# Re-planned arena: four-tile rings for the residual and normalised rows, and earlier loading of the first expert weights

A Trainium2 kernel in raw Bass, reviewed for correctness before it was run.

## The reference

~~~python
import jax, jax.numpy as jnp
from jax import lax
import numpy as np
D_MODEL = 1024
BATCH = 1
SEQ = 1024
DEPTH = 1
D_MIX = D_MODEL
HEAD_DIM = 64
CONV_WIDTH = (D_MIX * 3) // 8
FOURIER_WIDTH = D_MIX // 4
SGU_WIDTH = D_MIX - CONV_WIDTH - FOURIER_WIDTH
CONV_HEADS = CONV_WIDTH // HEAD_DIM
FOURIER_GROUPS = FOURIER_WIDTH // HEAD_DIM
SGU_HEADS = SGU_WIDTH // HEAD_DIM
W_IN_COLS = 2 * CONV_WIDTH + FOURIER_WIDTH + 2 * SGU_WIDTH
CONV_KSIZE = 31
SGU_CHUNK = 128
N_EXPERTS = 64
N_EXPERT_GROUPS = 8
EXPERTS_PER_GROUP = N_EXPERTS // N_EXPERT_GROUPS
TOP_K = 2
D_FF_EXPERT = D_MODEL // 2
EXPERT_BLOCK = 128
N_MOD = 6
EPS = 1e-6
kernel_name = "hybrid_conv_fourier_sgu_grouped_moe_encoder"
def rmsnorm(x, g):
    xf = x.astype(jnp.float32)
    y = xf * lax.rsqrt(jnp.mean(xf * xf, axis=-1, keepdims=True) + EPS)
    return (y * g.astype(jnp.float32)).astype(x.dtype)
def layernorm(x, g, b):
    xf = x.astype(jnp.float32)
    mu = jnp.mean(xf, axis=-1, keepdims=True)
    var = jnp.mean(jnp.square(xf - mu), axis=-1, keepdims=True)
    y = (xf - mu) * lax.rsqrt(var + EPS)
    return (y * g.astype(jnp.float32) + b.astype(jnp.float32)).astype(x.dtype)
def conv_module(za, conv_w, conv_b, gn_g, gn_b):
    a, g = jnp.split(za, 2, axis=-1)
    h = a * jax.nn.sigmoid(g)
    h = lax.conv_general_dilated(
        h, conv_w.reshape(CONV_KSIZE, 1, CONV_WIDTH).astype(h.dtype),
        window_strides=(1,), padding=[(CONV_KSIZE // 2, CONV_KSIZE // 2)],
        dimension_numbers=("NWC", "WIO", "NWC"),
        feature_group_count=CONV_WIDTH) + conv_b
    Bsz, S, _ = h.shape
    hg = h.reshape(Bsz, S, CONV_HEADS, HEAD_DIM)
    hg = layernorm(hg, jnp.ones((HEAD_DIM,), jnp.float32), jnp.zeros((HEAD_DIM,), jnp.float32))
    h = hg.reshape(Bsz, S, CONV_WIDTH) * gn_g + gn_b
    return jax.nn.silu(h)
def fourier_mix(zb):
    Bsz, S, _ = zb.shape
    xg = zb.reshape(Bsz, S, FOURIER_GROUPS, HEAD_DIM).astype(jnp.float32)
    f = jnp.fft.fftn(xg, axes=(1, 3), norm="ortho").real
    return f.reshape(Bsz, S, FOURIER_WIDTH).astype(zb.dtype)
def spatial_gating(zc, ln_g, ln_b, w_s, b_s):
    z = jax.nn.gelu(zc)
    u, v = jnp.split(z, 2, axis=-1)
    v = layernorm(v, ln_g, ln_b)
    Bsz, S, _ = v.shape
    vc = v.reshape(Bsz, S // SGU_CHUNK, SGU_CHUNK, SGU_HEADS, HEAD_DIM)
    vs = jnp.einsum("hpq,bnqhd->bnphd", w_s, vc) + b_s.T[:, :, None]
    return u * vs.reshape(Bsz, S, SGU_WIDTH)
def token_mixer(h, w_in, w_out, conv_w, conv_b, gn_g, gn_b, ln_g, ln_b, w_s, b_s):
    z = h @ w_in
    za = z[..., :2 * CONV_WIDTH]
    zb = z[..., 2 * CONV_WIDTH:2 * CONV_WIDTH + FOURIER_WIDTH]
    zc = z[..., 2 * CONV_WIDTH + FOURIER_WIDTH:]
    ya = conv_module(za, conv_w, conv_b, gn_g, gn_b)
    yb = fourier_mix(zb)
    yc = spatial_gating(zc, ln_g, ln_b, w_s, b_s)
    return jnp.concatenate([ya, yb, yc], axis=-1) @ w_out
def moe(h, router_w, router_b, w1, w3, w2):
    Bsz, S, D = h.shape
    N = Bsz * S
    M = N * TOP_K
    xt = h.reshape(N, D)
    probs = jax.nn.softmax((xt @ router_w).astype(jnp.float32), axis=-1)
    sel = probs + router_b.astype(jnp.float32)
    sel_g = sel.reshape(N, N_EXPERT_GROUPS, EXPERTS_PER_GROUP)
    gscore = jnp.sum(lax.top_k(sel_g, TOP_K)[0], axis=-1)
    gidx = jnp.argmax(gscore, axis=-1)
    in_grp = jnp.take_along_axis(sel_g, gidx[:, None, None], axis=1)[:, 0]
    _, local = lax.top_k(in_grp, TOP_K)
    eidx = gidx[:, None] * EXPERTS_PER_GROUP + local
    gw = jnp.take_along_axis(probs, eidx, axis=1)
    gw = gw / jnp.sum(gw, axis=-1, keepdims=True)
    e_flat = eidx.reshape(M).astype(jnp.int32)
    tok = jnp.arange(M, dtype=jnp.int32) // TOP_K
    w_flat = gw.reshape(M)
    order = jnp.argsort(e_flat)
    e_s, t_s, w_s = e_flat[order], tok[order], w_flat[order]
    counts = jnp.bincount(e_flat, length=N_EXPERTS).astype(jnp.int32)
    starts = jnp.cumsum(counts) - counts
    pcounts = (counts + EXPERT_BLOCK - 1) // EXPERT_BLOCK * EXPERT_BLOCK
    pends = jnp.cumsum(pcounts)
    pstarts = pends - pcounts
    dest = pstarts[e_s] + (jnp.arange(M, dtype=jnp.int32) - starts[e_s])
    n_blocks = (M + N_EXPERTS * (EXPERT_BLOCK - 1) + EXPERT_BLOCK - 1) // EXPERT_BLOCK
    xp = jnp.zeros((n_blocks * EXPERT_BLOCK, D), h.dtype).at[dest].set(xt[t_s])
    blk_start = jnp.arange(n_blocks, dtype=jnp.int32) * EXPERT_BLOCK
    blk_e = jnp.minimum(jnp.searchsorted(pends, blk_start, side="right"), N_EXPERTS - 1)
    def expert_block(args):
        xb, e = args
        return (jax.nn.silu(xb @ w1[e]) * (xb @ w3[e])) @ w2[e]
    yp = lax.map(expert_block, (xp.reshape(n_blocks, EXPERT_BLOCK, D), blk_e))
    yp = yp.reshape(n_blocks * EXPERT_BLOCK, D)
    contrib = (yp[dest] * w_s[:, None]).astype(h.dtype)
    y = jnp.zeros((N, D), h.dtype).at[t_s].add(contrib)
    return y.reshape(Bsz, S, D)
def setup_inputs(seed: int = 0) -> dict:
    key = jax.random.key(seed)
    ks = jax.random.split(key, 24)
    f32 = jnp.float32
    nrm = lambda k, shape, s: jax.random.normal(k, shape, f32) * s
    return {
        "x": nrm(ks[0], (BATCH, SEQ, D_MODEL), 1.0),
        "c": nrm(ks[1], (BATCH, D_MODEL), 1.0),
        "ln1_g": 1.0 + nrm(ks[2], (DEPTH, D_MODEL), 0.02),
        "ln2_g": 1.0 + nrm(ks[3], (DEPTH, D_MODEL), 0.02),
        "w_ada": nrm(ks[4], (DEPTH, D_MODEL, N_MOD * D_MODEL), 0.5 * D_MODEL ** -0.5),
        "b_ada": nrm(ks[5], (DEPTH, N_MOD * D_MODEL), 0.02),
        "w_in": nrm(ks[6], (DEPTH, D_MODEL, W_IN_COLS), D_MODEL ** -0.5),
        "w_out": nrm(ks[7], (DEPTH, D_MIX, D_MODEL), D_MIX ** -0.5),
        "conv_w": nrm(ks[8], (DEPTH, CONV_KSIZE, CONV_WIDTH), CONV_KSIZE ** -0.5),
        "conv_b": nrm(ks[9], (DEPTH, CONV_WIDTH), 0.02),
        "conv_gn_g": 1.0 + nrm(ks[10], (DEPTH, CONV_WIDTH), 0.02),
        "conv_gn_b": nrm(ks[11], (DEPTH, CONV_WIDTH), 0.02),
        "sgu_ln_g": 1.0 + nrm(ks[12], (DEPTH, SGU_WIDTH), 0.02),
        "sgu_ln_b": nrm(ks[13], (DEPTH, SGU_WIDTH), 0.02),
        "sgu_w": nrm(ks[14], (DEPTH, SGU_HEADS, SGU_CHUNK, SGU_CHUNK), SGU_CHUNK ** -0.5),
        "sgu_b": 1.0 + nrm(ks[15], (DEPTH, SGU_HEADS, SGU_CHUNK), 0.02),
        "router_w": nrm(ks[16], (D_MODEL, N_EXPERTS), D_MODEL ** -0.5),
        "router_b": nrm(ks[17], (N_EXPERTS,), 0.01),
        "exp_w1": nrm(ks[18], (DEPTH, N_EXPERTS, D_MODEL, D_FF_EXPERT), D_MODEL ** -0.5),
        "exp_w3": nrm(ks[19], (DEPTH, N_EXPERTS, D_MODEL, D_FF_EXPERT), D_MODEL ** -0.5),
        "exp_w2": nrm(ks[20], (DEPTH, N_EXPERTS, D_FF_EXPERT, D_MODEL), D_FF_EXPERT ** -0.5),
        "final_g": 1.0 + nrm(ks[21], (D_MODEL,), 0.02),
    }
def reference(x, c, ln1_g, ln2_g, w_ada, b_ada, w_in, w_out, conv_w, conv_b, conv_gn_g, conv_gn_b,
              sgu_ln_g, sgu_ln_b, sgu_w, sgu_b, router_w, router_b, exp_w1, exp_w3, exp_w2, final_g):
    c_act = jax.nn.silu(c)
    for l in range(DEPTH):
        mod = (c_act @ w_ada[l] + b_ada[l]).reshape(c.shape[0], N_MOD, D_MODEL)[:, :, None, :]
        shift1, scale1, gate1 = mod[:, 0], mod[:, 1], mod[:, 2]
        shift2, scale2, gate2 = mod[:, 3], mod[:, 4], mod[:, 5]
        h = rmsnorm(x, ln1_g[l]) * (1.0 + scale1) + shift1
        x = x + gate1 * token_mixer(h, w_in[l], w_out[l], conv_w[l], conv_b[l], conv_gn_g[l],
                                    conv_gn_b[l], sgu_ln_g[l], sgu_ln_b[l], sgu_w[l], sgu_b[l])
        h = rmsnorm(x, ln2_g[l]) * (1.0 + scale2) + shift2
        x = x + gate2 * moe(h, router_w, router_b, exp_w1[l], exp_w3[l], exp_w2[l])
    return rmsnorm(x, final_g)
_drawn_inputs = setup_inputs
def setup_inputs(seed=0):
    import zlib
    import numpy as np
    out = dict(_drawn_inputs(seed))
    spreads = {}
    factors = {'ln1_g': 2.895,
     'conv_b': 22.436,
     'conv_gn_g': 40.52,
     'conv_gn_b': 46.104,
     'sgu_ln_g': 21.15,
     'sgu_ln_b': 20.413,
     'sgu_b': 21.205,
     'final_g': 7.583,
     'ln2_g': 6.048}
    for name, (base, spread) in spreads.items():
        noise = np.random.default_rng([zlib.crc32(name.encode()), seed]).standard_normal(out[name].shape)
        drawn = base * np.exp(spread * noise) if base else spread * noise
        out[name] = __import__('jax').numpy.asarray(drawn.astype(out[name].dtype))
    for name, factor in factors.items():
        out[name] = (out[name] * factor).astype(out[name].dtype)
    return out
~~~

## The kernel before

This version passed the check below.

Parts that the change does not touch are left out, as marked.

~~~python
from contextlib import ExitStack
import concourse.bass as bass
from concourse import mybir
ALU = mybir.AluOpType
ACT = mybir.ActivationFunctionType
AX_X = mybir.AxisListType.X
F32 = mybir.dt.float32
I32 = mybir.dt.int32
P = 128
SEQ = 1024
D = 1024
TILES = SEQ // P
CH = D // P
HALF = 512
QUART = D // 4
CONV, FOUR, SGU = 384, 256, 384
TAPS = 31
PAD = TAPS // 2
PADW = SEQ + 2 * PAD
WIN = 2 * CONV + FOUR + 2 * SGU
EXPERTS, GROUPS, PER = 64, 8, 8
FF = 512
BLK = 32
SLOTS = 4
EXPERT_FLOATS = 3 * 4096
MAX_BLOCKS = EXPERTS + 2 * SEQ // BLK
EPS = 1e-6
BANKS = 8
EARLY = 4
AHEAD = 2
NEG = -3.0e38
C_ID, C_TRI, C_ONE, C_BD, C_DFT, C_EXC, C_INC, C_REV = 0, 128, 256, 384, 512, 768, 832, 896
C_GREV, C_THR, C_ALT, C_END = 960, 968, 1000, 1001
L_BLOCK, L_ROW, L_INDEX, L_QUARTER, L_REPEAT, L_END = 0, 128, 160, 168, 169, 297
RING = SLOTS * EXPERT_FLOATS
O_V = 0
O_PADH = O_V + 8 * SGU
O_WIN = O_PADH + 3 * PADW
O_WOUT = O_WIN + 8 * WIN - 8 * D
O_Y = O_WIN + 8 * WIN
O_D = O_Y + 8 * SEQ
O_H = O_D + 2 * 4096
O_SMALL = O_H + 8 * SEQ
assert EXPERT_FLOATS <= O_WOUT and O_WOUT + 8 * D <= O_Y and 2 * EXPERT_FLOATS <= O_Y + 8 * SEQ - 8 * HALF
def build(nc, x, c, ln1_g, ln2_g, w_ada, b_ada, w_in, w_out, conv_w, conv_b, conv_gn_g, conv_gn_b,
          sgu_ln_g, sgu_ln_b, sgu_w, sgu_b, router_w, router_b, exp_w1, exp_w3, exp_w2, final_g,
          consts, dft, out):
    ctx = ExitStack()
    with ctx:
        def sem(name):
            return ctx.enter_context(nc.semaphore(name))
        banks = ctx.enter_context(nc.psum_tensor("banks", [P, BANKS, HALF], F32))
        total = RING + 3360
        arena = ctx.enter_context(nc.sbuf_tensor("arena", [P, total], F32))
        table = ctx.enter_context(nc.sbuf_tensor("table", [1, EXPERTS + 1], I32))
        rows_at = ctx.enter_context(nc.sbuf_tensor("rows_at", [P, 3, 2 * TILES], I32))
        where = ctx.enter_context(nc.sbuf_tensor("where", [P, 1], I32))
        quarters = ctx.enter_context(nc.sbuf_tensor("quarters", [P, MAX_BLOCKS + 2], I32))
        mod_dram = nc.dram_tensor("mod_dram", [6 * D], F32)
        x2_dram = nc.dram_tensor("x2_dram", [SEQ, D], F32)
        xh_dram = nc.dram_tensor("xh_dram", [SEQ * 4, QUART], F32)
        ys_dram = nc.dram_tensor("ys_dram", [(MAX_BLOCKS + 1) * BLK, D], F32)
# ... lines 63 to 68 left out
                view = view.rearrange("p (a b) -> p a b", a=shape[0])
            if len(shape) == 3:
                view = view.rearrange("p (a b c) -> p a b c", a=shape[0], b=shape[1])
            return view
        v_t = at(O_V, TILES, SGU)
        pad_h = at(O_PADH, 3, PADW)
        squares = at(O_PADH, 6, HALF)
        w_in_s = at(O_WIN, CH, WIN)
        w_out_s = at(O_WOUT, CH, D)
        y_t = at(O_Y, CH, SEQ)
        x_t = at(O_Y, TILES, D)
        xt_four = y_t[:, 3:5, :]
        ada_s = at(O_D, 2, CH * HALF).rearrange("p a (c f) -> p a c f", c=CH)
        pq = at(O_WIN, TILES, 2 * 256).rearrange("p a (c f) -> p a c f", c=2)
        dft_s = at(O_D, 2, TILES, HALF)
        xr = at(O_D, TILES, D)
        h2_t = at(O_V, 2, CH, P)
        gate1 = at(O_V + 2 * D, D)
        gate1_b = at(O_V + 3 * D, D)
        h_t = at(O_H, CH, SEQ)
        x2 = at(O_H, TILES, D)
        used = {"mixing": O_SMALL, "kept": RING}
        most = {"mixing": RING, "kept": total}
        def small(*shape, life="mixing"):
            n = 1
            for s in shape:
                n *= s
            used[life] += n
            assert used[life] <= most[life], (life, used[life] - most[life])
            return at(used[life] - n, *shape)
        cst = small(C_END)
        tri, ones, bd = (cst[:, o:o + P] for o in (C_TRI, C_ONE, C_BD))
        ws_t = small(6, P)
        vec_rows = small(P)
        vecs = small(16)
        conv_t = small(3 * TAPS)
# ... lines 105 to 117 left out
        ident = small(P, life="kept")
        ab_jq = small(2, 2, 4, life="kept")
        ss, rstd = small(3, TILES, life="kept"), small(3, TILES, life="kept")
        eps = small(1, life="kept")
        gate_w = small(2, TILES, life="kept")
        scratch = small(D, life="kept")
        tmp_a, tmp_b, logit = (small(HALF, life="kept") for _ in range(3))
        gate2 = small(QUART, life="kept")
        xrow = tmp_a[:, 0:QUART]
        xrow_next = tmp_a[:, QUART:2 * QUART]
        xt_s = tmp_b[:, 0:QUART].rearrange("p (j q t) -> p j q t", j=2, q=4)
        y_s = logit[:, 0:QUART]
        ff_silu, ff, ff_t = scratch[:, 0:P], scratch[:, 256:256 + P], scratch[:, 512:512 + P]
        gate2_b = tmp_b[:, 0:QUART]
        late = tmp_a[:, 0:L_END]
        r0 = 8192
        prob, sel, sel2, hot1, hot2, cand, ranks, before = (at(r0 + i * HALF, HALF) for i in range(8))
        r1 = O_V
        best = tmp_b.rearrange("p (a g) -> p a g", a=8)
        tok = tmp_a[:, 304:368].rearrange("p (a t) -> p a t", a=8)
        cnt = at(r1 + 832, 4)
        nb_wide = at(r1 + 840, P)
        bounds = at(r1 + 968, 2, EXPERTS)
        in_block, in_row = at(r0, 2 * TILES, P), at(r0 + 2 * TILES * P, 2 * TILES, BLK)
        rows_list = at(r0 + 2 * TILES * (P + BLK), P)
        place = at(r1 + 1096, 2, 2 * TILES)
        def d_cols(vector):
            return vector.rearrange("(q p j) -> p q j", q=4, j=2)
        def d_tile(view):
            return view.rearrange("p (q j) -> p q j", q=4)
        def chunk(view, k):
            first = QUART * (k // 2) + k % 2
            return view[:, first:first - k % 2 + QUART:2]
        s_cst, s_vrows, s_convw, s_ws, s_small, s_c, s_cols = (sem(n) for n in (
            "consts_in", "vector_rows_in", "conv_w_in", "sgu_w_in", "sgu_b_in", "c_in", "columns_in"))
        s_x = [sem(f"x_in{i}") for i in range(2)]
        s_ada = [sem(f"ada_in{i}") for i in range(2)]
        s_win = [sem(f"w_in_in{i}") for i in range(4)]
        s_xr = [sem(f"x_again_in{i}") for i in range(TILES // 2)]
        s_dft, s_wout, s_gate1, s_gate2, s_rb = (sem(n) for n in (
            "dft_in", "w_out_in", "gate1_in", "gate2_in", "router_in"))
        filled, freed_a, freed_d = sem("bank_filled"), sem("bank_freed_by_act"), sem("bank_freed_by_dve")
        s_modout, s_modcols = sem("mod_rows_stored"), sem("mod_columns_in")
        s_eps, s_std, s_mv, s_vstd = (sem(n) for n in ("eps_ready", "deviations_ready", "v_variances", "v_deviations"))
        s_cact, s_cwide, s_ss, s_xhat, s_ab = (sem(n) for n in (
            "c_act_ready", "c_wide_ready", "squares_summed", "xhat_ready", "affine_ready"))
        s_zero, s_conv, s_gnsq, s_gnn, s_gn = (sem(n) for n in (
            "pad_zeroed", "conv_step", "centred_squared", "gn_scaled", "gn_ready"))
        s_vn, s_sg, s_x2, s_x2st, s_xhst = (sem(n) for n in (
            "v_ready", "gating_ready", "x2_ready", "x2_stored", "xhat_stored"))
        s_link = sem("dve_step")
        s_expin, s_exp, s_sums, s_wide, s_hot, s_late, s_tab, s_index = (sem(n) for n in (
            "logits_shifted", "exp_ready", "rank_inputs_ready", "counts_wide_ready", "places_ready",
            "late_constants_in", "table_ready", "index_list_ready"))
# ... lines 172 to 239 left out
        def _(sp):
            sp.dma_start(cst, consts[:, 0:C_END]).then_inc(s_cst, 16)
            sp.dma_start(ident, consts[:, C_ID:C_ID + P]).then_inc(s_cst, 16)
            sp.dma_start(c_col, c.rearrange("a (p c) -> p (a c)", c=CH)).then_inc(s_c, 16)
            for n in range(2):
# ... lines 245 to 248 left out
            sp.dma_start(x_t[:, 4:8, :], x.rearrange("(t p) d -> p t d", p=P)[:, 4:8, :]).then_inc(s_x[1], 16)
            for part, (f0, f1) in enumerate(((0, 2 * CONV), (2 * CONV, 1024), (1024 + SGU, WIN), (1024, 1024 + SGU))):
                for q in range(4):
                    sp.dma_start(w_in_s[:, 2 * q:2 * q + 2, f0:f1],
                                 w_in[q * QUART:(q + 1) * QUART, f0:f1].rearrange("(p j) f -> p j f", j=2)
                                 ).then_inc(s_win[part], 16)
                if part < 2:
                    for n in (4 + 2 * part, 5 + 2 * part):
                        ada_load(sp, n)
            for n in range(8, 12):
                ada_load(sp, n)
            sp.wait_ge(filled, index[("ada", 11)] + 1)
            sp.dma_start(dft_s, dft).then_inc(s_dft, 16)
            sp.wait_ge(filled, index[("u", 2, 1)] + 1)
            sp.dma_start(w_out_s, w_out.rearrange("(c p) d -> p c d", p=P)).then_inc(s_wout, 16)
            sp.wait_ge(filled, index[("U", 1)] + 1)
            for i in range(0, TILES, 2):
                sp.dma_start(xr[:, i:i + 2, :], x.rearrange("(t p) d -> p t d", p=P)[:, i:i + 2, :]).then_inc(s_xr[i // 2], 16)
            sp.wait_ge(s_modout, 64 * 8)
            sp.wait_ge(filled, index[("sg", 2, 1)] + 1)
            sp.dma_start(gate1, mod_dram.ap()[2 * D:3 * D].partition_broadcast(P)).then_inc(s_gate1, 16)
            sp.dma_start(gate1_b, b_ada[2 * D:3 * D].partition_broadcast(P)).then_inc(s_gate1, 16)
            def piece(e, slot, k):
                u, h = k // 2, k % 2
                if u < 2:
                    src = (exp_w1, exp_w3)[u][bass.ds(e, 1), h * 512:(h + 1) * 512, :].rearrange("e (q p j) f -> (e p) q (j f)", q=2, j=2)
                else:
                    src = exp_w2[bass.ds(e, 1), h * 256:(h + 1) * 256, :].rearrange("e (k p) d -> (e p) k d", k=2)
                sp.dma_start(at(slot * EXPERT_FLOATS + k * 2048, 2, D), src).then_inc(s_w[slot][k], 16)
            sp.wait_ge(s_gnn, 6)
            for k in range(2, 4):
                piece(0, 0, k)
            sp.wait_ge(freed_d, freed_at[index[("U", 1)]][1])
            sp.dma_start(late, consts[:, C_END:C_END + L_END]).then_inc(s_late, 16)
            def rows_out(i):
                sp.wait_ge(s_x2, 2 * i + 2)
                sp.dma_start(x2_dram.ap()[i * P:(i + 1) * P, :], x2[:, i, :]).then_inc(s_x2st, 16)
                sp.wait_ge(s_xhat, TILES + i + 1)
                sp.dma_start(xh_dram.ap()[4 * i * P:4 * (i + 1) * P, :].rearrange("(t q) c -> t (q c)", q=4), xr[:, i, :]).then_inc(s_xhst, 16)
            for i in range(TILES - 1):
                rows_out(i)
            sp.wait_ge(filled, index[("wo", TILES - 1, 1)] + 1)
            for k in range(6):
                piece(1, 1, k)
            rows_out(TILES - 1)
            sp.wait_ge(filled, index[("x2t", TILES - 1, 1)] + 1)
            sp.wait_ge(s_xhst, 16 * TILES)
            for k in range(6):
                piece(2, 2, k)
            sp.wait_ge(s_x2st, 16 * TILES)
            for k in range(4):
                piece(3, 3, k)
            sp.wait_ge(s_index, 1)
            for k in (0, 1, 4, 5):
                piece(0, 0, k)
            for k in range(4, 6):
                piece(3, 3, k)
            with sp.Fori(0, EXPERTS // SLOTS - 1) as r:
                for slot in range(SLOTS):
                    end = sp.value_load(table[0:1, bass.ds(r * SLOTS + (1 + slot), 1)], min_val=1, max_val=MAX_BLOCKS)
                    for k in range(6):
                        if k == 0:
                            sp.wait_ge(s_h13, end)
                        if k == 4:
                            sp.wait_ge(s_yp, end)
                        before, rounds = (slot, r + 2) if k >= AHEAD else ((slot - 1) % SLOTS, r + (2 if slot else 1))
                        sp.wait_ge(s_w[before][(k - AHEAD) % 6], rounds * 16)
                        piece(r * SLOTS + (SLOTS + slot), slot, k)
            end = sp.value_load(table[0:1, EXPERTS - SLOTS + 1:EXPERTS - SLOTS + 2], min_val=1, max_val=MAX_BLOCKS)
            sp.wait_ge(s_yp, end)
            sp.dma_start(at(0, TILES, D), x2_dram.ap().rearrange("(t p) d -> p t d", p=P)).then_inc(s_x2r, 16)
            sp.dma_start(at(8192, D), final_g.partition_broadcast(P)).then_inc(s_fg, 16)
            for i in range(TILES):
                sp.wait_ge(s_tout, i + 1)
                sp.dma_start(out[i * P:(i + 1) * P, :], at(3 * EXPERT_FLOATS + i * D, D)).then_inc(s_out, 16)
            sp.wait_ge(s_out, 16 * TILES)
        @block.gpsimd
        def _(pool):
# ... lines 327 to 332 left out
            for n, m in ((BSH1, 0), (BSC1, 1), (BSH2, 3), (BSC2, 4)):
                pool.dma_start(d_tile(col[:, n, :]), d_cols(b_ada[m * D:(m + 1) * D])).then_inc(s_cols, 16)
            for h in range(6):
                pool.dma_start(bs_b[64 * (h % 2):64 * (h % 2) + 64, h // 2, :], sgu_b[h, :].partition_broadcast(64)).then_inc(s_small, 16)
            for q in range(4):
                pool.dma_start(router_s[:, 2 * q:2 * q + 2, :], router_w[q * QUART:(q + 1) * QUART, :].rearrange("(p j) e -> p j e", j=2)
                               ).then_inc(s_rb, 16)
            pool.dma_start(router_bb, router_b.partition_broadcast(P)).then_inc(s_rb, 16)
            pool.memset(pad_h[:, :, 0:PAD], 0.0).then_inc(s_zero, 1)
            pool.memset(pad_h[:, :, PAD + SEQ:PADW], 0.0).then_inc(s_zero, 1)
            for n in range(4, 12):
                who, count = freed_at[index[("ada", n)]]
                pool.wait_ge(freed_a if who == "a" else freed_d, count)
                for q in range(4):
                    pool.dma_start(mod_dram.ap()[n * HALF + q * P:n * HALF + (q + 1) * P].rearrange("(a f) -> a f", a=1),
                                   mod_rows[32 * q:32 * q + 1, :]).then_inc(s_modout, 16)
            pool.wait_ge(s_modout, 64 * 8)
            for k, m in ((SH2, 3), (SC2, 4)):
                pool.dma_start(d_tile(col[:, k, :]), d_cols(mod_dram.ap()[m * D:(m + 1) * D])).then_inc(s_modcols, 16)
            pool.wait_ge(s_ss, TILES)
            pool.memset(scratch, 0.0).then_inc(s_zeros, 1)
            pool.wait_ge(s_zeros, 1)
            for n in range(EXPERTS * BLK, (MAX_BLOCKS + 1) * BLK, P):
                rows = min(P, (MAX_BLOCKS + 1) * BLK - n)
                pool.dma_start(ys_dram.ap()[n:n + rows, :], scratch[0:rows, :]).then_inc(s_yzero, 16)
            pool.wait_ge(freed_d, freed_at[index[("U", 1)]][1])
            for q in range(4):
                for dst, src in ((gate2, mod_dram.ap()), (gate2_b, b_ada)):
                    pool.dma_start(dst[32 * q:32 * q + 32, :],
                                   src[5 * D + q * QUART:5 * D + (q + 1) * QUART].partition_broadcast(32)).then_inc(s_gate2, 16)
            pool.wait_ge(s_index, 1)
            pool.wait_ge(s_xhst, 16 * TILES)
            def rows_in(n):
                pool.tensor_copy(where[:, 0:1], quarters[:, bass.ds(n, 1)]).then_inc(s_where, 1)
                pool.wait_ge(s_where, n + 1)
                pool.sem_inc(s_gathers, 1)
                pool.indirect_dma_start(out=xrow_next, out_offset=None, in_=xh_dram.ap(),
                                        in_offset=bass.IndirectOffsetOnAxis(ap=where[:, 0:1], axis=0)).then_inc(s_xrow, 16)
            rows_in(0)
            blocks = pool.value_load(table[0:1, EXPERTS:EXPERTS + 1], min_val=EXPERTS, max_val=MAX_BLOCKS)
# ... lines 373 to 383 left out
        def _(pe):
# ... lines 385 to 457 left out
            for g, entry in enumerate(order):
# ... lines 459 to 507 left out
                elif kind == "gm":
                    pe.wait_ge(s_conv, TAPS * (key[1] + 1))
                    pe.matmul(ps, bd, y_t[:, key[1], key[2] * HALF:(key[2] + 1) * HALF], start=True, stop=True).then_inc(filled, 1)
                elif kind == "gv":
                    n = 2 * key[1] + key[2]
# ... lines 513 to 522 left out
                    last.then_inc(filled, 1)
                elif kind == "wo":
                    i, s = key[1:]
                    if (i, s) == (0, 0):
                        pe.wait_ge(s_wout, 16)
                        pe.wait_ge(freed_d, freed_at[index[("U", 1)]][1])
                        pe.wait_ge(s_sg, 6)
                        pe.wait_ge(s_gn, 6)
                    for n, k in enumerate((0, 1, 2, 5, 6, 7, 3, 4)):
                        last = pe.matmul(ps, y_t[:, k, i * P:(i + 1) * P], w_out_s[:, k, s * HALF:(s + 1) * HALF], start=(n == 0), stop=(n == CH - 1))
                    last.then_inc(filled, 1)
                elif kind == "x2t":
                    i, h = key[1:]
                    pe.wait_ge(s_xhat, TILES + i + 1)
                    for j in range(4):
                        last = pe.transpose(ps[:, j * P:(j + 1) * P], chunk(xr[:, i, :], 4 * h + j), ident)
                    last.then_inc(filled, 1)
                elif kind == "lg":
                    i = key[1]
                    if i == 0:
                        pe.wait_ge(s_rb, 80)
                    for h in range(2):
                        who, count = freed_at[index[("x2t", i, h)]]
                        pe.wait_ge(freed_a if who == "a" else freed_d, count)
                    for k in range(CH):
                        last = pe.matmul(ps[:, 0:EXPERTS], h2_t[:, i % 2, k, :], router_s[:, k, :], start=(k == 0), stop=(k == CH - 1))
                    last.then_inc(filled, 1)
                elif kind == "rank":
                    pe.wait_ge(s_sums, 1)
                    pe.matmul(ps, tri, ranks, start=True, stop=False)
                    pe.matmul(ps, ones, before, start=False, stop=True).then_inc(filled, 1)
# ... lines 554 to 558 left out
                elif kind == "bounds":
                    pe.wait_ge(s_wide, 1)
                    pe.matmul(ps[:, 0:EXPERTS], nb_wide[0:EXPERTS, :], cst[0:EXPERTS, C_INC:C_INC + EXPERTS], start=True, stop=True, skip_group_check=True)
                    pe.matmul(ps[:, EXPERTS:2 * EXPERTS], nb_wide[0:EXPERTS, :], cst[0:EXPERTS, C_EXC:C_EXC + EXPERTS], start=True, stop=True, skip_group_check=True).then_inc(filled, 1)
                elif kind == "index":
                    for m in range(2 * TILES):
# ... lines 565 to 593 left out
            def hidden_transposes(n):
                pe.wait_ge(s_ff, n + 1)
                pe.transpose(ft_p[:, 0:P], ff, ident).then_inc(s_ftp, 1)
            def up_and_next(n, slot):
                pe.wait_ge(s_xts, n + 1)
# ... lines 599 to 626 left out
        def _(act):
# ... lines 628 to 630 left out
            def root(dst, src, sums):
                act.wait_ge(s_ss, sums)
                nc.scalar.activation(dst, src, ACT.Sqrt, bias=eps, scale=1.0 / D).then_inc(s_std, 1)
            act.wait_ge(s_eps, 1)
            act.wait_ge(s_c, 16)
            nc.scalar.activation(c_act, c_col, ACT.Silu).then_inc(s_cact, 1)
            for i in range(TILES):
                if i % 4 == 0:
                    act.wait_ge(s_x[i // 4], 16)
                if i:
                    act.wait_ge(s_ss, i)
                nc.scalar.activation(scratch, x_t[:, i, :], ACT.Square, accum_out=ss[:, 0, i:i + 1]).then_inc(s_ss, 1)
                if i % 4 == 3:
                    root(rstd[:, 0, i - 3:i + 1], ss[:, 0, i - 3:i + 1], i + 1)
            def gn_squares(n):
                act.wait_ge(freed_d, freed_at[index[("gm", n // 2, n % 2)]][1])
                act.wait_ge(s_conv, 3 * TAPS)
                nc.scalar.activation(squares[:, n, :], y_t[:, n // 2, (n % 2) * HALF:(n % 2 + 1) * HALF], ACT.Square).then_inc(s_gnsq, 1)
            def gn_silu(n):
                act.wait_ge(s_gnn, n + 1)
                cc, part = n // 2, y_t[:, n // 2, (n % 2) * HALF:(n % 2 + 1) * HALF]
                nc.scalar.activation(part, part, ACT.Silu, bias=vecs[:, 6 + cc:7 + cc], scale=vecs[:, 3 + cc:4 + cc]).then_inc(s_gn, 1)
            act.wait_ge(s_ab, 1)
            for entry in order:
# ... lines 655 to 677 left out
                elif kind == "ada":
                    if key[1] > 4:
                        act.wait_ge(s_modout, 64 * (key[1] - 4))
                    last = nc.scalar.activation(mod_rows, ps[:, 0:P], ACT.Copy)
                elif kind == "b":
# ... lines 683 to 690 left out
                    act.wait_ge(s_sg, 5 + key[1])
                    last = nc.scalar.activation((tmp_a, tmp_b)[key[1]], ps, ACT.Copy)
                elif kind == "pq":
                    last = nc.scalar.activation(pq[:, key[1], :, :].rearrange("p a b -> p (a b)"), ps, ACT.Copy)
                last.then_inc(freed_a, 1)
                if key == ("pq", TILES - 1):
                    for n in range(6):
                        gn_silu(n)
            act.wait_ge(s_ab, 2)
            zeroed = 16 * -(-(MAX_BLOCKS + 1 - EXPERTS) * BLK // P)
            act.wait_ge(s_yzero, zeroed)
            for i in range(TILES + 1):
                if i < TILES:
                    act.wait_ge(s_x2, 2 * i + 2)
                    act.wait_ge(s_ss, TILES + i)
                    nc.scalar.activation(scratch, x2[:, i, :], ACT.Square, accum_out=ss[:, 1, i:i + 1]).then_inc(s_ss, 1)
                    root(rstd[:, 1, i:i + 1], ss[:, 1, i:i + 1], TILES + i + 1)
                if i >= 1:
                    ps = begin("x2t", i - 1, 0)
                    if i >= 3:
                        act.wait_ge(filled, index[("lg", i - 3)] + 1)
                    for j in range(4):
                        last = nc.scalar.activation(h2_t[:, (i - 1) % 2, j, :], ps[:, j * P:(j + 1) * P], ACT.Identity,
                                                    bias=ab[:, 3, j:j + 1], scale=ab[:, 2, j:j + 1])
                    last.then_inc(freed_a, 1)
                if i == EARLY + 1:
                    act.wait_ge(s_expin, 1)
                    part = prob[:, 0:EARLY * EXPERTS]
                    nc.scalar.activation(part, part, ACT.Exp).then_inc(s_exp, 1)
            act.wait_ge(s_expin, 2)
            part = prob[:, EARLY * EXPERTS:]
            nc.scalar.activation(part, part, ACT.Exp).then_inc(s_exp, 1)
            act.wait_ge(s_tab, 1)
            act.sem_inc(s_yst, 16)
# ... lines 725 to 730 left out
            def result_out(n):
                act.wait_ge(s_y, n + 2)
                act.dma_start(ys_dram.ap()[bass.ds(n * BLK, BLK), :].rearrange("r (q c) -> q r c", q=4), y_s).then_inc(s_yst, 16)
            def rows_on(n, first=False):
                act.wait_ge(s_xrow, (n + 1) * 16)
# ... lines 736 to 750 left out
            for i in range(TILES + 1):
# ... lines 752 to 755 left out
                if i >= 1:
                    act.wait_ge(s_t3, i)
                    act.wait_ge(s_ss, 2 * TILES + i - 1)
                    nc.scalar.activation(scratch, at(3 * EXPERT_FLOATS + (i - 1) * D, D), ACT.Square,
                                         accum_out=ss[:, 2, i - 1:i]).then_inc(s_ss, 1)
                    root(rstd[:, 2, i - 1:i], ss[:, 2, i - 1:i], 2 * TILES + i)
        @block.vector
        def _(dve):
# ... lines 764 to 777 left out
            def x_hat(half):
# ... lines 779 to 781 left out
                for i in range(first, first + 4):
                    v.tensor_scalar(x_t[:, i, :], x_t[:, i, :], rstd[:, 0, i:i + 1], None, ALU.mult).then_inc(s_xhat, 1)
            for n in range(5):
                if n == 2:
# ... lines 786 to 857 left out
            def fourier(cc):
# ... lines 859 to 861 left out
                v.tensor_tensor(y_t[:, 3 + cc, 0:HALF], ps, sin, ALU.subtract)
                v.tensor_tensor(y_t[:, 3 + cc, SEQ - 1:HALF:-1], ps[:, 1:HALF], sin[:, 1:HALF], ALU.add).then_inc(freed_d, 1)
            dve.wait_ge(s_conv, 3 * TAPS)
            for n in range(6):
# ... lines 866 to 868 left out
            for n in range(6):
# ... lines 870 to 874 left out
                v.scalar_tensor_tensor(t.rearrange("p (a b) -> p a b", a=4), ps.rearrange("p (a b) -> p a b", a=4), vecs[:, 9 + j:10 + j],
                                       gain_k[:, j, :].unsqueeze(1).broadcast_to([P, 4, P]), ALU.mult, ALU.add).then_inc(freed_d, 1)
                dve.wait_ge(freed_d, freed_at[index[("sg", j, hh)]][1])
                part = y_t[:, 5 + j, hh * HALF:(hh + 1) * HALF]
                v.tensor_tensor(part, part, t, ALU.mult).then_inc(s_sg, 1)
            fourier(0)
            ps = begin("mid")
# ... lines 882 to 889 left out
            def picked(dst, values, hot, t0=0, t1=TILES):
                link(v.tensor_tensor(te(cand)[:, t0:t1, :], te(values)[:, t0:t1, :], te(hot)[:, t0:t1, :], ALU.mult))
                link(v.tensor_reduce(dst, te(cand)[:, t0:t1, :], AX_X, ALU.add))
            def route(part, t0, t1):
                n = t1 - t0
                def tiles(view):
# ... lines 896 to 904 left out
                def over_pe(row):
                    return groups(row).unsqueeze(2).broadcast_to([P, n * GROUPS, PER])
                dve.wait_ge(freed_d, freed_at[index[("lg", t1 - 1)]][1])
                top, total_e = tok[:, 0, t0:t1], tok[:, 1, t0:t1]
                link(v.tensor_reduce(top, tiles(logit), AX_X, ALU.max))
                v.tensor_tensor(tiles(prob), tiles(logit), over_e(top), ALU.subtract).then_inc(s_expin, 1)
                dve.wait_ge(s_exp, part + 1)
                link(v.tensor_reduce(total_e, tiles(prob), AX_X, ALU.add))
                link(v.reciprocal(total_e, total_e))
# ... lines 914 to 941 left out
                picked(first, prob, hot1, t0, t1)
                picked(second, prob, hot2, t0, t1)
                link(v.tensor_tensor(both, first, second, ALU.add))
                link(v.reciprocal(both, both))
                v.tensor_tensor(gate_w[:, 0, t0:t1], first, both, ALU.mult)
                link(v.tensor_tensor(gate_w[:, 1, t0:t1], second, both, ALU.mult))
            dve.wait_ge(s_modcols, 32)
            affine(2, 3, SC2, BSC2, SH2, BSH2, LN2)
            dve.wait_ge(s_ab, 2)
            v.tensor_copy(ab_jq[:, 0, :, :], ab[:, 2, :].rearrange("p (q j) -> p j q", q=4))
            v.tensor_copy(ab_jq[:, 1, :, :], ab[:, 3, :].rearrange("p (q j) -> p j q", q=4))
            dve.wait_ge(s_gate1, 32)
            link(v.tensor_tensor(gate1, gate1, gate1_b, ALU.add))
            for i in range(TILES + 2):
                if i < TILES:
                    if i % 2 == 0:
                        dve.wait_ge(s_xr[i // 2], 16)
                    for s in range(2):
                        ps = begin("wo", i, s)
                        part = x2[:, i, s * HALF:(s + 1) * HALF]
                        v.tensor_tensor(part, ps, gate1[:, s * HALF:(s + 1) * HALF], ALU.mult).then_inc(freed_d, 1)
                        dve.wait_ge(freed_d, freed_at[index[("wo", i, s)]][1])
                        v.tensor_tensor(part, part, xr[:, i, s * HALF:(s + 1) * HALF], ALU.add).then_inc(s_x2, 1)
                if 1 <= i <= TILES:
                    ps = begin("x2t", i - 1, 1)
                    if i >= 3:
                        dve.wait_ge(filled, index[("lg", i - 3)] + 1)
                    for j in range(4):
                        last = v.tensor_scalar(h2_t[:, (i - 1) % 2, 4 + j, :], ps[:, j * P:(j + 1) * P],
                                               ab[:, 2, 4 + j:5 + j], ab[:, 3, 4 + j:5 + j], ALU.mult, ALU.add)
                    last.then_inc(freed_d, 1)
                if i >= 2:
                    ps = begin("lg", i - 2)
                    v.tensor_copy(logit[:, (i - 2) * EXPERTS:(i - 1) * EXPERTS], ps[:, 0:EXPERTS]).then_inc(freed_d, 1)
                if i < TILES:
                    dve.wait_ge(s_std, 2 + i + 1)
                    link(v.reciprocal(rstd[:, 1, i:i + 1], rstd[:, 1, i:i + 1]))
                    v.tensor_scalar(xr[:, i, :], x2[:, i, :], rstd[:, 1, i:i + 1], None, ALU.mult).then_inc(s_xhat, 1)
                if i == 1:
                    dve.wait_ge(s_gate2, 128)
                    link(v.tensor_tensor(gate2, gate2, gate2_b, ALU.add))
                if i == EARLY + 1:
                    route(0, 0, EARLY)
                    weights(0, EARLY)
            route(1, EARLY, TILES)
            v.memset(tok[:, 7, :], 0.0).then_inc(s_sums, 1)
            ps_rank = begin("rank")
            v.tensor_copy(sel, ps_rank).then_inc(freed_d, 1)
            ps = begin("count")
            v.tensor_copy(cnt[0:EXPERTS, 0:1], ps[0:EXPERTS, 0:1]).then_inc(freed_d, 1)
            dve.wait_ge(freed_d, freed_at[index[("count",)]][1])
            link(v.tensor_scalar(best[0:EXPERTS, 7, 0:SEQ // BLK], cst[0:EXPERTS, C_THR:C_THR + SEQ // BLK], cnt[0:EXPERTS, 0:1], None, ALU.is_lt))
            link(v.tensor_reduce(cnt[0:EXPERTS, 1:2], best[0:EXPERTS, 7, 0:SEQ // BLK], AX_X, ALU.add))
            link(v.tensor_scalar(cnt[0:EXPERTS, 1:2], cnt[0:EXPERTS, 1:2], 1.0, None, ALU.add))
            v.tensor_scalar(nb_wide[0:EXPERTS, :], ones[0:EXPERTS, :], cnt[0:EXPERTS, 1:2], None, ALU.mult).then_inc(s_wide, 1)
            weights(EARLY, TILES)
            ps = begin("bounds")
            v.tensor_copy(bounds, ps[:, 0:2 * EXPERTS].rearrange("p (a e) -> p a e", a=2)).then_inc(freed_d, 1)
            dve.wait_ge(freed_d, freed_at[index[("bounds",)]][1])
            ends, first_block = bounds[:, 0, :], bounds[:, 1, :]
            link(v.scalar_tensor_tensor(te(sel2), over_t(first_block), float(BLK), te(sel), ALU.mult, ALU.add))
# ... lines 1003 to 1016 left out
            for k in range(2):
                same(in_block[:, k * TILES:(k + 1) * TILES, :], place[:, 0, k * TILES:(k + 1) * TILES], L_BLOCK, P).then_inc(s_hot, 1)
            v.tensor_copy(table[0:1, 1:EXPERTS + 1], ends[0:1, :])
            v.memset(table[0:1, 0:1], 0).then_inc(s_tab, 1)
# ... lines 1021 to 1023 left out
            ps = begin("repeat")
            v.tensor_scalar(quarters[:, 0:P], ps[:, 0:P], late[:, L_QUARTER:L_QUARTER + 1], None, ALU.add).then_inc(freed_d, 1)
            v.memset(tok[:, 1, :], 0.0).then_inc(s_y, 1)
            dve.wait_ge(freed_d, freed_at[index[("repeat",)]][1])
            v.memset(tok[:, 2, :], 0.0).then_inc(s_index, 1)
            def x_ready(n, first=False):
# ... lines 1030 to 1035 left out
                dve.wait_ge(s_xtm, n + 1)
                v.tensor_tensor(xt_v, xt_v, ab_jq[:, 1, :, :].rearrange("p j q -> p (j q)").unsqueeze(2).broadcast_to([P, CH, BLK]), ALU.add).then_inc(s_xts, 1)
            def hidden(n):
                dve.wait_ge(s_silu, n + 1)
# ... lines 1040 to 1059 left out
            for i in range(TILES + 1):
                if i < TILES:
                    total_i = at(3 * EXPERT_FLOATS + i * D, D)
                    dve.wait_ge(s_t1, i + 1)
                    v.scalar_tensor_tensor(total_i, at(2 * EXPERT_FLOATS + i * D, D), gate_w[:, 1, i:i + 1], at(EXPERT_FLOATS + i * D, D),
                                           ALU.mult, ALU.add).then_inc(s_t2, 1)
                    dve.wait_ge(s_t2, i + 1)
                    v.tensor_tensor(total_i, total_i, at(i * D, D), ALU.add).then_inc(s_t3, 1)
                if i >= 1:
                    dve.wait_ge(s_std, 2 + TILES + i)
                    link(v.reciprocal(rstd[:, 2, i - 1:i], rstd[:, 2, i - 1:i]))
                    total_i = at(3 * EXPERT_FLOATS + (i - 1) * D, D)
                    v.scalar_tensor_tensor(total_i, total_i, rstd[:, 2, i - 1:i], at(8192, D), ALU.mult, ALU.mult).then_inc(s_tout, 1)
def kernel(x, c, ln1_g, ln2_g, w_ada, b_ada, w_in, w_out, conv_w, conv_b, conv_gn_g, conv_gn_b,
           sgu_ln_g, sgu_ln_b, sgu_w, sgu_b, router_w, router_b, exp_w1, exp_w3, exp_w2, final_g):
# ... lines 1075 to 1110 left out
    for name, a in inputs.items():
        a = np.ascontiguousarray(a)
        arrays[f"in_{name}"] = a
        args.append(nc.dram_tensor(f"in_{name}", a.shape, mybir.dt.from_np(a.dtype), kind="ExternalInput").ap())
    out = nc.dram_tensor("out", (SEQ, D), F32, kind="ExternalOutput").ap()
# ... lines 1116 to 1119 left out
~~~

## The change

The change shortens the wait for the first expert weights by freeing ring memory sooner. The reloaded rows `xr` and the new residual `x2` shrink from eight tiles to four each and share the old DFT area, with tile i at position `i % 4`. The padded convolution input moves behind `h_t`, and the routing buffers move to 4096..8192 and into `scratch`. As a result, parts of slots 3 and 2 can be fetched as soon as the last input projection has run, and slot 1 and parts of slot 0 as soon as the output projection and router logits are done.

~~~diff
--- before.py
+++ after.py
@@ -33,16 +33,16 @@
 C_GREV, C_THR, C_ALT, C_END = 960, 968, 1000, 1001
 L_BLOCK, L_ROW, L_INDEX, L_QUARTER, L_REPEAT, L_END = 0, 128, 160, 168, 169, 297
 RING = SLOTS * EXPERT_FLOATS
 O_V = 0
-O_PADH = O_V + 8 * SGU
-O_WIN = O_PADH + 3 * PADW
+O_WIN = O_V + 8 * SGU
 O_WOUT = O_WIN + 8 * WIN - 8 * D
 O_Y = O_WIN + 8 * WIN
 O_D = O_Y + 8 * SEQ
 O_H = O_D + 2 * 4096
-O_SMALL = O_H + 8 * SEQ
-assert EXPERT_FLOATS <= O_WOUT and O_WOUT + 8 * D <= O_Y and 2 * EXPERT_FLOATS <= O_Y + 8 * SEQ - 8 * HALF
+O_PADH = O_H + 8 * SEQ
+O_SMALL = O_PADH + 3 * PADW
+assert O_H <= 3 * EXPERT_FLOATS - 2048 and 3 * EXPERT_FLOATS + 8192 <= O_SMALL and 8192 <= O_WOUT
 def build(nc, x, c, ln1_g, ln2_g, w_ada, b_ada, w_in, w_out, conv_w, conv_b, conv_gn_g, conv_gn_b,
           sgu_ln_g, sgu_ln_b, sgu_w, sgu_b, router_w, router_b, exp_w1, exp_w3, exp_w2, final_g,
           consts, dft, out):
     ctx = ExitStack()
@@ -80,14 +80,14 @@
         xt_four = y_t[:, 3:5, :]
         ada_s = at(O_D, 2, CH * HALF).rearrange("p a (c f) -> p a c f", c=CH)
         pq = at(O_WIN, TILES, 2 * 256).rearrange("p a (c f) -> p a c f", c=2)
         dft_s = at(O_D, 2, TILES, HALF)
-        xr = at(O_D, TILES, D)
+        xr = at(O_D, 4, D)
         h2_t = at(O_V, 2, CH, P)
         gate1 = at(O_V + 2 * D, D)
         gate1_b = at(O_V + 3 * D, D)
         h_t = at(O_H, CH, SEQ)
-        x2 = at(O_H, TILES, D)
+        x2 = at(O_D + 4 * D, 4, D)
         used = {"mixing": O_SMALL, "kept": RING}
         most = {"mixing": RING, "kept": total}
         def small(*shape, life="mixing"):
             n = 1
@@ -129,19 +129,17 @@
         y_s = logit[:, 0:QUART]
         ff_silu, ff, ff_t = scratch[:, 0:P], scratch[:, 256:256 + P], scratch[:, 512:512 + P]
         gate2_b = tmp_b[:, 0:QUART]
         late = tmp_a[:, 0:L_END]
-        r0 = 8192
+        r0 = 4096
         prob, sel, sel2, hot1, hot2, cand, ranks, before = (at(r0 + i * HALF, HALF) for i in range(8))
-        r1 = O_V
         best = tmp_b.rearrange("p (a g) -> p a g", a=8)
         tok = tmp_a[:, 304:368].rearrange("p (a t) -> p a t", a=8)
-        cnt = at(r1 + 832, 4)
-        nb_wide = at(r1 + 840, P)
-        bounds = at(r1 + 968, 2, EXPERTS)
+        cnt, nb_wide = scratch[:, 0:4], scratch[:, P:2 * P]
+        bounds = scratch[:, 2 * P:3 * P].rearrange("p (a e) -> p a e", a=2)
         in_block, in_row = at(r0, 2 * TILES, P), at(r0 + 2 * TILES * P, 2 * TILES, BLK)
         rows_list = at(r0 + 2 * TILES * (P + BLK), P)
-        place = at(r1 + 1096, 2, 2 * TILES)
+        place = scratch[:, 3 * P:3 * P + 4 * TILES].rearrange("p (a m) -> p a m", a=2)
         def d_cols(vector):
             return vector.rearrange("(q p j) -> p q j", q=4, j=2)
         def d_tile(view):
             return view.rearrange("p (q j) -> p q j", q=4)
@@ -152,9 +150,9 @@
             "consts_in", "vector_rows_in", "conv_w_in", "sgu_w_in", "sgu_b_in", "c_in", "columns_in"))
         s_x = [sem(f"x_in{i}") for i in range(2)]
         s_ada = [sem(f"ada_in{i}") for i in range(2)]
         s_win = [sem(f"w_in_in{i}") for i in range(4)]
-        s_xr = [sem(f"x_again_in{i}") for i in range(TILES // 2)]
+        s_xr = [sem(f"x_again_in{i}") for i in range(TILES)]
         s_dft, s_wout, s_gate1, s_gate2, s_rb = (sem(n) for n in (
             "dft_in", "w_out_in", "gate1_in", "gate2_in", "router_in"))
         filled, freed_a, freed_d = sem("bank_filled"), sem("bank_freed_by_act"), sem("bank_freed_by_dve")
         s_modout, s_modcols = sem("mod_rows_stored"), sem("mod_columns_in")
@@ -260,47 +258,58 @@
             sp.wait_ge(filled, index[("ada", 11)] + 1)
             sp.dma_start(dft_s, dft).then_inc(s_dft, 16)
             sp.wait_ge(filled, index[("u", 2, 1)] + 1)
             sp.dma_start(w_out_s, w_out.rearrange("(c p) d -> p c d", p=P)).then_inc(s_wout, 16)
-            sp.wait_ge(filled, index[("U", 1)] + 1)
-            for i in range(0, TILES, 2):
-                sp.dma_start(xr[:, i:i + 2, :], x.rearrange("(t p) d -> p t d", p=P)[:, i:i + 2, :]).then_inc(s_xr[i // 2], 16)
-            sp.wait_ge(s_modout, 64 * 8)
-            sp.wait_ge(filled, index[("sg", 2, 1)] + 1)
-            sp.dma_start(gate1, mod_dram.ap()[2 * D:3 * D].partition_broadcast(P)).then_inc(s_gate1, 16)
-            sp.dma_start(gate1_b, b_ada[2 * D:3 * D].partition_broadcast(P)).then_inc(s_gate1, 16)
             def piece(e, slot, k):
                 u, h = k // 2, k % 2
                 if u < 2:
                     src = (exp_w1, exp_w3)[u][bass.ds(e, 1), h * 512:(h + 1) * 512, :].rearrange("e (q p j) f -> (e p) q (j f)", q=2, j=2)
                 else:
                     src = exp_w2[bass.ds(e, 1), h * 256:(h + 1) * 256, :].rearrange("e (k p) d -> (e p) k d", k=2)
                 sp.dma_start(at(slot * EXPERT_FLOATS + k * 2048, 2, D), src).then_inc(s_w[slot][k], 16)
+            for k in range(2):
+                piece(3, 3, k)
+            piece(2, 2, 5)
+            sp.wait_ge(filled, index[("U", 1)] + 1)
+            def x_again(i):
+                sp.dma_start(xr[:, i % 4, :], x[i * P:(i + 1) * P, :]).then_inc(s_xr[i], 16)
+            for i in range(4):
+                x_again(i)
+            sp.wait_ge(s_modout, 64 * 8)
+            sp.wait_ge(filled, index[("sg", 2, 1)] + 1)
+            sp.dma_start(gate1, mod_dram.ap()[2 * D:3 * D].partition_broadcast(P)).then_inc(s_gate1, 16)
+            sp.dma_start(gate1_b, b_ada[2 * D:3 * D].partition_broadcast(P)).then_inc(s_gate1, 16)
             sp.wait_ge(s_gnn, 6)
             for k in range(2, 4):
-                piece(0, 0, k)
+                piece(3, 3, k)
             sp.wait_ge(freed_d, freed_at[index[("U", 1)]][1])
             sp.dma_start(late, consts[:, C_END:C_END + L_END]).then_inc(s_late, 16)
             def rows_out(i):
                 sp.wait_ge(s_x2, 2 * i + 2)
-                sp.dma_start(x2_dram.ap()[i * P:(i + 1) * P, :], x2[:, i, :]).then_inc(s_x2st, 16)
+                sp.dma_start(x2_dram.ap()[i * P:(i + 1) * P, :], x2[:, i % 4, :]).then_inc(s_x2st, 16)
                 sp.wait_ge(s_xhat, TILES + i + 1)
-                sp.dma_start(xh_dram.ap()[4 * i * P:4 * (i + 1) * P, :].rearrange("(t q) c -> t (q c)", q=4), xr[:, i, :]).then_inc(s_xhst, 16)
+                sp.dma_start(xh_dram.ap()[4 * i * P:4 * (i + 1) * P, :].rearrange("(t q) c -> t (q c)", q=4), xr[:, i % 4, :]).then_inc(s_xhst, 16)
             for i in range(TILES - 1):
                 rows_out(i)
+                if i < 4:
+                    sp.wait_ge(filled, index[("x2t", i, 1)] + 1)
+                    sp.wait_ge(s_xhst, 16 * (i + 1))
+                    x_again(i + 4)
             sp.wait_ge(filled, index[("wo", TILES - 1, 1)] + 1)
             for k in range(6):
                 piece(1, 1, k)
+            for k in range(4, 6):
+                piece(0, 0, k)
             rows_out(TILES - 1)
-            sp.wait_ge(filled, index[("x2t", TILES - 1, 1)] + 1)
+            sp.wait_ge(filled, index[("lg", TILES - 1)] + 1)
+            for k in range(2):
+                piece(0, 0, k)
             sp.wait_ge(s_xhst, 16 * TILES)
-            for k in range(6):
+            sp.wait_ge(s_x2st, 16 * TILES)
+            for k in range(5):
                 piece(2, 2, k)
-            sp.wait_ge(s_x2st, 16 * TILES)
-            for k in range(4):
-                piece(3, 3, k)
             sp.wait_ge(s_index, 1)
-            for k in (0, 1, 4, 5):
+            for k in range(2, 4):
                 piece(0, 0, k)
             for k in range(4, 6):
                 piece(3, 3, k)
             with sp.Fori(0, EXPERTS // SLOTS - 1) as r:
@@ -534,9 +543,9 @@
                 elif kind == "x2t":
                     i, h = key[1:]
                     pe.wait_ge(s_xhat, TILES + i + 1)
                     for j in range(4):
-                        last = pe.transpose(ps[:, j * P:(j + 1) * P], chunk(xr[:, i, :], 4 * h + j), ident)
+                        last = pe.transpose(ps[:, j * P:(j + 1) * P], chunk(xr[:, i % 4, :], 4 * h + j), ident)
                     last.then_inc(filled, 1)
                 elif kind == "lg":
                     i = key[1]
                     if i == 0:
@@ -702,9 +711,9 @@
             for i in range(TILES + 1):
                 if i < TILES:
                     act.wait_ge(s_x2, 2 * i + 2)
                     act.wait_ge(s_ss, TILES + i)
-                    nc.scalar.activation(scratch, x2[:, i, :], ACT.Square, accum_out=ss[:, 1, i:i + 1]).then_inc(s_ss, 1)
+                    nc.scalar.activation(scratch, x2[:, i % 4, :], ACT.Square, accum_out=ss[:, 1, i:i + 1]).then_inc(s_ss, 1)
                     root(rstd[:, 1, i:i + 1], ss[:, 1, i:i + 1], TILES + i + 1)
                 if i >= 1:
                     ps = begin("x2t", i - 1, 0)
                     if i >= 3:
@@ -953,16 +962,17 @@
             dve.wait_ge(s_gate1, 32)
             link(v.tensor_tensor(gate1, gate1, gate1_b, ALU.add))
             for i in range(TILES + 2):
                 if i < TILES:
-                    if i % 2 == 0:
-                        dve.wait_ge(s_xr[i // 2], 16)
+                    dve.wait_ge(s_xr[i], 16)
+                    if i >= 4:
+                        dve.wait_ge(s_x2st, 16 * (i - 3))
                     for s in range(2):
                         ps = begin("wo", i, s)
-                        part = x2[:, i, s * HALF:(s + 1) * HALF]
+                        part = x2[:, i % 4, s * HALF:(s + 1) * HALF]
                         v.tensor_tensor(part, ps, gate1[:, s * HALF:(s + 1) * HALF], ALU.mult).then_inc(freed_d, 1)
                         dve.wait_ge(freed_d, freed_at[index[("wo", i, s)]][1])
-                        v.tensor_tensor(part, part, xr[:, i, s * HALF:(s + 1) * HALF], ALU.add).then_inc(s_x2, 1)
+                        v.tensor_tensor(part, part, xr[:, i % 4, s * HALF:(s + 1) * HALF], ALU.add).then_inc(s_x2, 1)
                 if 1 <= i <= TILES:
                     ps = begin("x2t", i - 1, 1)
                     if i >= 3:
                         dve.wait_ge(filled, index[("lg", i - 3)] + 1)
@@ -975,9 +985,9 @@
                     v.tensor_copy(logit[:, (i - 2) * EXPERTS:(i - 1) * EXPERTS], ps[:, 0:EXPERTS]).then_inc(freed_d, 1)
                 if i < TILES:
                     dve.wait_ge(s_std, 2 + i + 1)
                     link(v.reciprocal(rstd[:, 1, i:i + 1], rstd[:, 1, i:i + 1]))
-                    v.tensor_scalar(xr[:, i, :], x2[:, i, :], rstd[:, 1, i:i + 1], None, ALU.mult).then_inc(s_xhat, 1)
+                    v.tensor_scalar(xr[:, i % 4, :], x2[:, i % 4, :], rstd[:, 1, i:i + 1], None, ALU.mult).then_inc(s_xhat, 1)
                 if i == 1:
                     dve.wait_ge(s_gate2, 128)
                     link(v.tensor_tensor(gate2, gate2, gate2_b, ALU.add))
                 if i == EARLY + 1:
~~~

## The check

The check is the build for the chip, then a run in the instruction-level simulator with its race detector on. The run must end, and the outputs must be finite and agree with the reference within bounds. The ways it can end:

A. it passes
B. a data race: two accesses to the same memory (SBUF, PSUM or DRAM) that nothing orders, a PSUM bank conflict among them
C. a semaphore race: a wait that different increments can meet, or an increment or clear that is not ordered with a wait and can change what the wait sees
D. deadlock or hang: instructions wait on each other for ever, whether the build finds the cycle, the simulator stops, or the run times out
E. NaN or inf turns up in an output or on the way
F. wrong values: finite, but they differ from the reference by more than the check allows
G. a read of memory that was never written or still holds another tile's data, or an access out of bounds
H. the build refuses the kernel: no space, an operand or instruction that the hardware rules do not allow, or a check of the builder such as low-precision accumulation
I. the chip stops the program with an error

## The review, before the run

**Layout, in floats.**
- `v_t` 0..3072, `w_in_s` 3072..17408, `w_out_s` 9216..17408, `y_t` 17408..25600.
- `xr` 25600..29696, `x2` 29696..33792, `h_t` 33792..41984, `pad_h` 41984..45146.
- `O_SMALL` stays 45146, so the small buffers fit as before. The three terms of the assert hold: 33792 ≤ 34816, 45056 ≤ 45146 and 8192 ≤ 9216.

**Early expert pieces.**
- Slot 3 pieces 0 and 1 (36864..40960) and slot 2 piece 5 (34816..36864) land inside `h_t`, after `("u", 2, 1)` is filled. The `w_out_s` load behind the same wait already needs every reader of `w_in_s` finished, and those matmuls are the visible use of `h_t`. Safe.
- Slot 3 pieces 2 and 3 (40960..45056) cover `pad_h` and `squares`. They follow `sp.wait_ge(s_gnn, 6)`, the wait the old slot 0 pieces used over the same buffers. Safe.
- Slot 1, and slot 0 pieces 4 and 5, touch `w_out_s` and `y_t` only after `("wo", 7, 1)`. Safe.
- Slot 0 pieces 0 and 1 cover `h2_t`, `gate1` and `gate1_b`. `("lg", 7)` implies DVE has drained `x2t(7,1)`, hence `wo(7)`. Safe.
- Slot 2 pieces 0 to 4 wait for every store. Slot 0 pieces 2 and 3 wait for `s_index`.
- Each of the 24 first pieces is issued exactly once.

**Moved small buffers.**
- `gate1_b` (3072..4096) now lies over `pq`. SP has passed `("U", 1)`, and DVE handles `mid` between the Fourier halves, so `pq` is dead.
- `cnt`, `nb_wide`, `bounds` and `place` in `scratch` follow ACT's last Square through `s_std`. They precede `ff_silu` and `ff` through `s_index`. Shapes match the old views.

**The `xr` ring.** `x_again(i + 4)` follows `s_xhat` (in `rows_out`), `("x2t", i, 1)` and `s_xhst >= 16 * (i + 1)`. SP takes that last wait before issuing the next xhat store, so only one such store is open and the count is exact. Each reload has its own semaphore. Safe.

**The `x2` ring.** ACT's and DVE's reads of tile i-4 are finished through `s_std` and DVE's own waits on `s_link` in the trips between. The store to `x2_dram` is guarded only by `dve.wait_ge(s_x2st, 16 * (i - 3))`. This place deserves the least trust.
- All eight stores add 16 to the one semaphore `s_x2st`. SP never waits on it between stores; its only wait is the final `16 * TILES`.
- Before store 1, SP waits for `s_xhst >= 16`, which belongs to a different DMA. It also waits for compute semaphores. None of these says that store 0 has landed.
- When DVE reaches i = 4 it waits for 16, while stores 0 to 3 may all have been issued, worth up to 64. Ten increments of store 0 and six of store 1 meet the wait, and so does all of store 1 alone. At i = 5, 6 and 7 the waits for 32, 48 and 64 have the same ambiguity.
- The Trainium skill's DMA page says completion is not FIFO per issuing engine, and that two DMAs in flight on one semaphore can satisfy a wait early. Issue from the same SP queue does not close the gap.
- If the wait passes early, DVE overwrites `x2[:, i % 4, :]` while store i-4 still reads it.

The old kernel waited on this semaphore only for its total. Elsewhere it is careful: `s_x`, `s_xr`, `s_win` and `s_w[slot][k]` are split. The partial waits on `s_modout` are safe because the next stores are issued only after ACT's wait. `s_x2st` is the one new partial count without that order. One semaphore per store, or a wait on `s_x2st` before the next store is issued, would close it.

**Deadlock.** PE fills `x2t(3,1)` without needing DVE's trip 4, assuming a ring of eight banks. Tiles 4 to 7 therefore reload without a cycle.

**Numerics, shapes and uninitialised reads.** The arithmetic is unchanged. `x[i * P:(i + 1) * P, :]` matches `xr[:, i % 4, :]`, and no new read precedes its write.

The main reason it could still pass is a detector that treats one queue's DMAs as completing in order. The stores are also far apart in time.

A 0.25, B 0.12, C 0.53, D 0.03, E 0.01, F 0.02, G 0.02, H 0.02, I 0.00

Forecast: C.

## The result

The version passed the check.

## Which parts matter

Each of these was run through the same check:

- the change without its part at lines 133 to 270 (from `r0 = 8192`) of the kernel before: was refused by the build ("IndexError: slice (Some(4), Some(6), None) for dimension 1 is out of range [0, 4] for [128, 4, 1024] /   line 1135, in kernel: build(nc, *args, out) /   line 239, in build: @block.sync")
- the change without its part at lines 278 to 290 (from `sp.wait_ge(s_gnn, 6)`) of the kernel before: was refused by the build ("IndexError: index 4 for dimension 1 is out of range [0, 4) for [128, 4, 1024]. Note bass does not support negative indexing. /   line 1110, in kernel: build(nc, *args, out) /   line 237, in build: @block.sync")
- the change without its part at lines 706 to 979 (from `nc.scalar.activation(scratch, x2[:, i, :], ACT.Square, accum_out=ss[:,`) of the kernel before: was refused by the build ("IndexError: index 4 for dimension 1 is out of range [0, 4) for [128, 4, 1024]. Note bass does not support negative indexing. /   line 1125, in kernel: build(nc, *args, out) /   line 635, in build: @block.scalar")

## Why

The run passed. The three partial versions were all refused with an `IndexError`. They show only that the four-tile shapes and the `i % 4` indexing belong together; none of them tests an ordering. What follows comes from reading the code.

**The `x2` ring.** DVE writes tile i over tile i-4 after `dve.wait_ge(s_xr[i], 16)` and `dve.wait_ge(s_x2st, 16 * (i - 3))`.
- SP issues the `x2` store of tile i-4, then its `xh` store, on one queue. Then it runs `sp.wait_ge(s_xhst, 16 * (i + 1))` with its own i, before `x_again(i + 4)` and before the next `x2` store.
- Both stores have 128 rows on each side, which by the Trainium skill's DMA page gives all 16 engines. The same page says an engine's semaphore write lands only after every earlier write from that engine. So a full `s_xhst` count means the `x2` store before it has landed too, with its increments.
- Stores 1 to 4 are therefore each issued after the store before them has landed. The waits for 16, 32, 48 and 64 (trips 4 to 7) cannot be met by a later store's early increments.
- `s_xr[i]` carries the same fact to DVE a second way, because `x_again(i)` is issued behind that `s_xhst` wait.

The result does not show which rule the detector applies. It may order one queue's DMAs, or take each completion as one step.

**The `xr` ring.** The reload waits for the transposes (`("x2t", i, 1)`) and for the `xh` store. `s_xr` has one semaphore per tile. Without the `s_xhst` wait, the argument above would no longer hold as written (not run).

**`x2` over the DFT table.** `x2` is 29696..33792, inside `dft_s`. DVE's first write follows `s_xr[0]`, and that load follows `("U", 1)`.

**Routing buffers.** They take 4096..8192, while `w_out_s` now starts at 9216. With `r0` left at 8192, trip 5's `route(0, 0, EARLY)` and `weights(0, EARLY)` could write over `w_out_s` while later `wo` matmuls still need it (not run). Slot 0 pieces 2 and 3 cover 4096..8192 and wait for `s_index`.

**Early pieces.**
- Slot 3 pieces 0 and 1 and slot 2 piece 5 cover 34816..40960, inside `h_t`, after `("u", 2, 1)`.
- Slot 3 pieces 2 and 3 end at 45056, below `O_SMALL` at 45146, and follow `sp.wait_ge(s_gnn, 6)`.
- Slot 0 pieces 0 and 1 cover `h2_t` and `gate1`, and wait for `("lg", TILES - 1)`.
- Slot 2 pieces 0 to 4 cover both rings and wait for all stores. Each of the 24 first pieces is issued once on its own `s_w[slot][k]`.

**`scratch` views.** `cnt`, `nb_wide`, `bounds` and `place` are written after DVE's trip 7, which waits on `s_std` behind ACT's last Square of that phase.

Not settled: the order of matmul groups is left out above, so "last reader" for `h_t` and `pq` rests on the passing run. Whether the explicit `s_x2st` wait is needed at all was not run.

## On a chip

On a chip the `x2` ring relies on the two stores of a tile using the same 16 engines and on an increment landing after that engine's earlier writes; the Trainium skill's DMA page states both rules, but the lowered access patterns are not shown. If the two stores were split over different engines, a full `s_xhst` count would no longer cover the `x2` store, and `s_x2st` alone would be open to early increments.

## The review in hindsight

The review chose C on `s_x2st`, and that was wrong. It noted rightly that "Before store 1, SP waits for `s_xhst >= 16`, which belongs to a different DMA". The step that failed is the conclusion, "None of these says that store 0 has landed."

It assumed that a semaphore of another DMA says nothing about this one. The two stores leave one queue in order, and their shapes put both on all 16 engines. An engine's increment lands after its earlier writes, so the later store's full count covers the earlier store. "Ten increments of store 0 and six of store 1" cannot then occur, because store 1 is not issued until `s_xhst` reaches 16.

The review cited the warning that completion is not FIFO per issuing engine, without checking that the page's case is a later one-engine DMA after a 16-engine one. It also never followed `dve.wait_ge(s_xr[i], 16)` back through `x_again(i)` to the same wait. Its arithmetic on the layout and the early pieces agrees with the passing run.

## What to carry to other kernels

When a full buffer becomes a ring, trace every wait the producer passes between two trips, waits on other semaphores included, before calling a shared count ambiguous. For DMAs from one queue, work out which engines each uses: without another wait between them, a later DMA's full count says nothing about an earlier one's share on an engine that the later one does not use. A part left out that is refused for a shape error says nothing about the waits in that part.
